# A change to a kernel

A Trainium2 kernel in raw Bass. Each change is traced through the code before it is run; then its result is given, and at the end why.

## The inputs

From the reference program:

~~~python
D_MODEL = 1024
BATCH = 1
SEQ = 512
DEPTH = 1
DEC_BATCH = 8
DEC_SEQ = 4
PAST_LEN = 256
PAGE_SIZE = 128
N_META = 16
EPS = 1e-6
D_FF = 2816
NH_M = 4
DH_M = D_MODEL // NH_M
D_M = NH_M * DH_M
CONV_W = 4
CHUNK_M = 64
NH_D = 8
DH_D = D_MODEL // (2 * NH_D)
DK_D = 2 * DH_D
DV_D = 2 * DH_D
D_D = NH_D * DV_D
ROT_DIM = DH_D // 4
ROPE_THETA = 500000.0
Q_BLOCK = 128
IN_WIDTHS = (D_M, D_M, NH_M, NH_M, NH_D * DK_D, NH_D * DK_D, D_D, D_MODEL, D_MODEL)
N_IN = sum(IN_WIDTHS)
kernel_name = "mlstm_diffattn_gated_hybrid_step"
~~~

The reference program's inputs, by name, type and shape:

~~~text
x_prompt: float32 [1, 512, 1024]
x_sample: float32 [8, 4, 1024]
cache_k: float32 [1, 20, 128, 8, 128]
cache_v: float32 [1, 20, 128, 8, 128]
page_table: int32 [8, 2]
state_C: float32 [1, 8, 4, 256, 256]
state_n: float32 [1, 8, 4, 256]
state_m: float32 [1, 8, 4]
state_conv: float32 [1, 8, 3, 1024]
meta_tokens: float32 [16, 1024]
ffn1_norm: float32 [1, 1024]
ffn1_w_gate: float32 [1, 1024, 2816]
ffn1_w_up: float32 [1, 1024, 2816]
ffn1_w_down: float32 [1, 2816, 1024]
mix_norm: float32 [1, 1024]
w_in: float32 [1, 1024, 7176]
conv_w: float32 [1, 4, 1024]
conv_b: float32 [1, 1024]
w_mq: float32 [1, 4, 256, 256]
w_mk: float32 [1, 4, 256, 256]
w_mv: float32 [1, 4, 256, 256]
b_igate: float32 [1, 4]
b_fgate: float32 [1, 4]
mlstm_norm: float32 [1, 4, 256]
lambda_q1: float32 [1, 64]
lambda_k1: float32 [1, 64]
lambda_q2: float32 [1, 64]
lambda_k2: float32 [1, 64]
subln: float32 [1, 128]
w_proj_a: float32 [1, 1024, 1024]
w_proj_b: float32 [1, 1024, 1024]
w_out: float32 [1, 1024, 1024]
ffn2_norm: float32 [1, 1024]
ffn2_w_gate: float32 [1, 1024, 2816]
ffn2_w_up: float32 [1, 1024, 2816]
ffn2_w_down: float32 [1, 2816, 1024]
final_norm: float32 [1024]
~~~

## The kernel

This version passes the check below. Parts that the changes do not touch are left out, as marked.

~~~python
from contextlib import ExitStack
import numpy as np
import concourse.bass as bass
from concourse import mybir
D = 1024
SEQ, NMETA, NB, DSEQ = 512, 16, 8, 4
PAST, PAGE = 256, 128
DFF = 2816
HM, DHM = 4, 256
HD, DHD = 8, 64
ROT, THETA = 16, 500000.0
EPS = 1e-6
LAMBDA_INIT = 0.2
NP_ = SEQ + NMETA
NS = NB * DSEQ
T = NP_ + NS
H2 = T // 2
DT = D // 128
# ... lines 19 to 26 left out
BLOCKS = [(0, 128), (128, 128), (256, 128), (384, 128), (512, 16), (NP_, NS)]
WOFF = [0, 528, 928, 1200, 1344, 1360]
EXT = 3 + NP_ + NB * 7
# ... lines 30 to 81 left out
def build(nc, ins, outs, const_ap):
# ... lines 83 to 89 left out
    with ctx:
        cursor = [16512]
        def at(name, shape, dt, offset=None):
            size = int(np.prod(shape[1:])) * 4
            if offset is None:
                offset = cursor[0]
                cursor[0] += (size + 31) // 32 * 32
            return nc.alloc_sbuf_tensor_at(name, shape, dt, offset=offset)
# ... lines 98 to 100 left out
        slots = cursor[0]
# ... lines 102 to 112 left out
        R = cursor[0]
        mlw = at("mlw", [128, 3, 2 * HM, DHM], f32, slots)
        kpage = at("kpage", [128, 2, 2, D], f32, slots)
        vpage = at("vpage", [128, 2, D], f32, slots + 16384)
        kout = at("kout", [128, 2, D], f32, slots)
        h_hi = at("h_hi", [128, FT, T], f32r, R)
        h_lo = at("h_lo", [128, FT, T], f32r, R + FT * T * 4)
        xtok = at("xtok", [112, 5, D], f32, R)
        vecs = at("vecs", [G_N, 128], f32, R + 5 * D * 4)
        lrow = at("lrow", [1, 4, DHD], f32, R + 5 * D * 4 + 512)
        lprod = at("lprod", [1, 4 * DHD], f32, R + 5 * D * 4 + 512 + 1024)
        TB4 = DT * T * 4
        RQ = R + EXT * DT * 4 + TB4
        E = at("E", [128, DT, EXT], f32, R)
        cc = at("cc", [128, DT, T], f32, R + EXT * DT * 4)
        qm = at("qm", [128, DT, T], f32, RQ)
        km = at("km", [128, DT, T], f32, RQ + TB4)
        RV = RQ + 2 * TB4
        vtok = at("vtok", [128, 6, D], f32, RV)
        RW = RV + 6 * D * 4
        rows = at("rows", [HM, 5, T], f32, RW)
        ktok = at("ktok", [128, 6, D], f32, R)
        P6 = at("P6", [128, 1392], f32, R + 6 * D * 4)
        tC = at("tC", [128, 2, T], f32, R + 6 * D * 4 + 5568)
        small2 = at("small2", [128, 512], f32, RW + 5 * T * 4)
# ... lines 138 to 141 left out
        gw_lo = at("gw_lo", [128, DT, 36], f32r, RQ + 2304)
        sconv = at("sconv", [24, D], f32, RQ + 4096)
        cvt = at("cvt", [128, DT, 27], f32, slots + 24576)
        cvo = at("cvo", [27, D], f32, slots + 24576 + 1024)
# ... lines 146 to 152 stand in the diff
        npo = at("npo", [1, D], f32, slots + 27648)
        assert slots + 27648 + 4096 <= slots_end
        hm_hi = at("hm_hi", [128, DT, T], f32r, R)
        hm_lo = at("hm_lo", [128, DT, T], f32r, R + TB4)
# ... lines 157 to 159 left out
        Pat = [at(f"Pat{i}", [128, 2, NP_], f32, R + 2 * TB4 + 2 * NP_ * 4 * i if i < 2 else slots + 24576)
# ... lines 161 to 163 left out
        Qbd = at("Qbd", [128, NB, HD, 64], f32, R + 2 * TB4)
# ... lines 165 to 169 left out
        KT = [[at(f"KT{b}{i}", [128, 4, PAST + NS], f32, o) for i, o in enumerate(where)] for b, where in
              enumerate(((slots + 24576, slots + 24576 + KT4), (R - 256 - 3 * T * 4, RW + 3328)))]
        assert slots + 24576 + 2 * KT4 <= slots_end and KT4 <= 3 * T * 4 and 3328 + KT4 <= 5 * T * 4
# ... lines 173 to 178 left out
        ps = ctx.enter_context(nc.psum_tensor("ps", [128, 8, 512], f32))
# ... lines 180 to 194 left out
        dec8 = small2[0:NB, 208:212]
        nT = small2[:, 244:308].rearrange("p (k s) -> p k s", k=2)
        qs = at("qs", [128, DT, NS], f32, slots + 31744)
# ... lines 198 to 201 left out
        def sem(name):
            return ctx.enter_context(nc.semaphore(name))
# ... lines 204 to 208 left out
        ring_full, ring_act, ring_dve = sem("ring_full"), sem("ring_act"), sem("ring_dve")
        evac = [sem(f"evac{s}") for s in range(2)]
        tile_hi, tile_lo, om_prod = sem("tile_hi"), sem("tile_lo"), sem("om_prod")
        act_step, dve_step = sem("act_step"), sem("dve_step")
# ... lines 213 to 258 left out
        def product(pe, p, j, s, bank, x_hi, x_lo, k0=0, first=True, last=True):
            pe.wait_ge(lo_done[s], j + (p.before + 1))
            for half in range(2):
                cols = slice(half * H2, (half + 1) * H2)
                for k in range(p.nk):
                    for a, (w, x) in enumerate(((w_hi, x_hi), (w_hi, x_lo), (w_lo, x_hi))):
                        mm = pe.matmul(ps[:, bank + half, 0:H2], w[s][:, k, :], x[:, k0 + k, cols],
# ... lines 266 to 268 left out
        def two(bank):
            return ps[:, bank:bank + 2, 0:H2]
        def tok(t):
            return t.rearrange("p (b n) -> p b n", b=2)
# ... lines 273 to 279 left out
        STAGES = ["load", "norm1", "up1", "down1", "norm2", "xm", "project", "states", "heads", "om",
                  "a_qkv", "rotary", "attend", "sample", "subln", "b", "out", "norm3", "up2", "down2", "last"]
        def begin(eng, name):
            for s in (pe_stage, act_stage, dve_stage):
                eng.wait_ge(s, STAGES.index(name))
        def end(eng, s):
# ... lines 286 to 293 stand in the diff
            "subln": ["a"] * HD,
            "last": ["a", "d", "a", "d", "a"],
        }
        jobs, first_job = [], {}
        for key, who in RING.items():
            first_job[key] = len(jobs)
            jobs += who
        def ring_bank(n):
            return 2 * (n % 4)
        def score_job(b):
# ... lines 304 to 309 stand in the diff
            if n >= 4:
                ring_done(pe, n - 4)
        def ring_wait(eng, n):
            eng.wait_ge(ring_full, n + 1)
            return ring_bank(n)
        def wide(bank, rows_, cols):
            return ps[0:rows_, bank:bank + 2, :].rearrange("p b n -> p (b n)")[:, 0:cols]
        in_x, in_small = sem("in_x"), sem("in_small")
# ... lines 318 to 324 stand in the diff
        st_c = sem("st_c")
        ones_ready, lam_row, lam_exp, lam_neg = sem("ones_ready"), sem("lam_row"), sem("lam_exp"), sem("lam_neg")
        sq_ready, sq_used, rstd_ready = sem("sq_ready"), sem("sq_used"), sem("rstd_ready")
        xt_ready, xhi_ready, xlo_done = sem("xt_ready"), sem("xhi_ready"), sem("xlo_done")
        gw_zero, ghi, glo, gates_full, gates_read = (sem("gw_zero"), sem("ghi"), sem("glo"), sem("gates_full"),
                                                     sem("gates_read"))
        xs_ready, cvt_ready, conv_ready, c_ready = sem("xs_ready"), sem("cvt_ready"), sem("conv_ready"), sem("c_ready")
        row_arg, row_fun, m_ready = sem("row_arg"), sem("row_fun"), sem("m_ready")
        qs_ready, kwb_ready = sem("qs_ready"), sem("kwb_ready")
        ct_full, ct_ready, cu_full, c_new, iq_full = sem("ct_full"), sem("ct_ready"), sem("cu_full"), sem("c_new"), sem("iq_full")
# ... lines 335 to 347 left out
        pairs = [(h, b) for h in range(HM) for b in range(NB)]
        block = ctx.enter_context(nc.Block())
        @block.sync
        def _(sp):
            xp = ins["x_prompt"][0]
            sp.dma_start(con[:, :], const_ap[:, 0:C_N]).then_inc(in_c, 16)
            sp.dma_start(xtok[0:16, 0, :], ins["meta_tokens"]).then_inc(in_x, 16)
# ... lines 355 to 358 left out
            sp.dma_start(xtok[80:112, 4, :], ins["x_sample"].rearrange("b t d -> (b t) d")).then_inc(in_x, 16)
# ... lines 360 to 363 left out
            sp.dma_start(vecs[G_CW:G_CW + 32, :],
                         ins["conv_w"][0].rearrange("j (i p) -> (j i) p", p=128)).then_inc(in_small, 16)
            sp.dma_start(vecs[G_ML:G_ML + 8, :],
                         ins["mlstm_norm"][0].rearrange("h (i p) -> (h i) p", p=128)).then_inc(in_small, 16)
            sp.dma_start(vecs[G_SUB:G_SUB + 1, :], ins["subln"]).then_inc(in_small, 16)
            for i, name in enumerate(("lambda_q1", "lambda_k1", "lambda_q2", "lambda_k2")):
                sp.dma_start(lrow[0:1, i, :], ins[name]).then_inc(in_small, 16)
            with nc.allow_non_contiguous_dma(reason="a few words"):
                sp.dma_start(bgate[:, 0:1], ins["b_igate"].rearrange("a h -> h a")).then_inc(in_small, 16)
                sp.dma_start(bgate[:, 1:2], ins["b_fgate"].rearrange("a h -> h a")).then_inc(in_small, 16)
                sp.dma_start(m0row, ins["state_m"][0].rearrange("b h -> h b")).then_inc(in_small, 16)
# ... lines 375 to 392 left out
            sp.dma_start(sconv[:, :], ins["state_conv"][0].rearrange("b j d -> (b j) d")).then_inc(in_sc, 16)
            sp.dma_start(page_sb[0:1, :], ins["page_table"].rearrange("b g -> (b g)").unsqueeze(0)).then_inc(in_page, 16)
            begin(sp, "project")
            for i, name in enumerate(("w_mv", "w_mq", "w_mk")):
                sp.dma_start(mlw[:, i, :, :], ins[name][0].rearrange("h (k p) n -> p (h k) n", p=128)).then_inc(in_mlw, 16)
# ... lines 398 to 406 left out
            sp.dma_start(nst[:, :, :], ins["state_n"][0]).then_inc(in_n, 16)
            sp.dma_start(nrow[:, :], ins["state_n"][0].rearrange("b h d -> (b h) d")).then_inc(in_n, 16)
# ... lines 409 to 427 left out
            for i in range(4):
                sp.wait_ge(st_state[i], 16 * len(pairs) // 4)
# ... lines 430 to 435 left out
            sp.dma_start(trig[:, :, :], const_ap[:, C_COS:C_ALL].rearrange("p (c t) -> p c t", c=2)).then_inc(in_trig, 16)
            stream(p_qkv)
            for part in range(2):
                for i, (t0, n) in enumerate(BLOCKS):
                    ring_done(sp, first_job["rotary"] + 16 + 6 * part + i)
                    if part == 0:
                        dst = v_prompt[0, 0, t0:t0 + n] if i < 5 else v_sample[0].rearrange("b t h d -> (b t) h d")
                        sp.dma_start(dst.rearrange("t h d -> t (h d)"), vtok[0:n, i, :]).then_inc(stored, 16)
# ... lines 444 to 450 left out
            def page(b, g):
                return bass.ds(sp.value_load(page_sb[0:1, 2 * b + g:2 * b + g + 1], min_val=0, max_val=N_POOL - 1), 1)
            def load_k(b):
                if b >= 2:
                    sp.wait_ge(ring_full, score_job(b - 2) + 4)
                for g in range(2):
# ... lines 457 to 467 stand in the diff
            load_k(2)
            for b in range(1, NB):
                if b + 2 < NB:
                    load_k(b + 2)
# ... lines 472 to 477 left out
            for t in range(5):
# ... lines 479 to 481 left out
                elif t < 4:
# ... lines 483 to 488 left out
        def _(pe):
            def transpose(out, in_, k):
                return pe.transpose(out, in_, con[0:k, C_ID:C_ID + k])
            def transpose8(n, in_of, nt, k=128):
                for i in range(DT):
                    mm = transpose(ps[0:nt, ring_bank(n) + i // 4, 128 * (i % 4):128 * (i % 4) + 128], in_of(i), k)
                mm.then_inc(ring_full, 1)
# ... lines 496 to 527 left out
            for i in range(DT):
# ... lines 529 to 532 left out
                mm.then_inc(ring_full, 1)
# ... lines 534 to 538 left out
            pe.matmul(ps[:, ring_bank(DT) + 1, 0:1], ones[0:1, :], lam2[:, 2:3], start=True, stop=True).then_inc(ring_full, 1)
# ... lines 540 to 570 left out
            mm.then_inc(ring_full, 1)
            n += 1
            pe.wait_ge(in_mlw, 48)
            for blk, (t0, nt) in enumerate(BLOCKS):
# ... lines 575 to 583 left out
                mm.then_inc(ring_full, 1)
# ... lines 585 to 591 left out
            for blk, (t0, nt) in enumerate(BLOCKS):
                for w, r in enumerate((1, 0)):
                    transpose(ps[0:nt, ring_bank(n), 8 * blk + 4 * w:8 * blk + 4 * w + 4], rows[:, r, t0:t0 + nt], HM)
            transpose(ps[0:NB, ring_bank(n), 64:68], wlast, HM)
# ... lines 596 to 598 left out
            mm.then_inc(ring_full, 1)
            n += 1
            for i in range(DT):
                h, m = i // 2, i % 2
                pe.wait_ge(c_ready, 2 * h + 2)
                for w in range(2):
                    ring_free(pe, n)
                    for half in range(2):
                        for k in range(2):
                            mm = pe.matmul(ps[:, ring_bank(n) + half, 0:H2],
                                           mlw[:, 1 + w, 2 * h + k, 128 * m:128 * m + 128],
                                           cc[:, 2 * h + k, half * H2:(half + 1) * H2], start=k == 0, stop=k == 1)
                    mm.then_inc(ring_full, 1)
                    n += 1
            ring_done(pe, n - 1)
            for blk, (t0, nt) in enumerate(BLOCKS):
                ring_free(pe, n)
                transpose8(n, lambda i: km[:, i, t0:t0 + nt], nt)
                n += 1
            end(pe, pe_stage)
            begin(pe, "states")
            pe.wait_ge(in_n, 32)
            for k in range(2):
                mm = transpose(ps[:, ring_bank(n), 32 * k:32 * k + 32], nrow[:, 128 * k:128 * k + 128], NS)
# ... lines 623 to 628 stand in the diff
                    pe.wait_ge(ct_ready, n - 1)
                for vt in range(2):
                    for kt in range(2):
                        c0 = kt * DHM + vt * 128
                        mm = transpose(ps[:, n % 2, c0:c0 + 128], Cb[:, n % 4, vt, 128 * kt:128 * kt + 128], 128)
                mm.then_inc(ct_full, 1)
                if n >= 2:
                    pe.wait_ge(c_new, n - 1)
                if b == 0:
# ... lines 638 to 653 stand in the diff
            mm.then_inc(nn_full, 1)
            for h in range(HM):
                if h >= 1:
# ... lines 657 to 663 stand in the diff
                mm.then_inc(cf_full, 1)
            pe.wait_ge(n_new, 1)
            for half in range(2):
                for blk in range(5):
                    nt = BLOCKS[blk][1]
                    mm = pe.matmul(ps[0:1, 4 + half, :], ones[0:nt, 0:1],
                                   ktok[0:nt, blk, 512 * half:512 * half + 512], start=blk == 0, stop=blk == 4)
# ... lines 671 to 673 left out
            for h in range(HM):
# ... lines 675 to 684 left out
                def score(out, blk, q0, nq):
                    t0, nt = BLOCKS[blk]
                    for k in range(2):
                        mm = pe.matmul(out, km[:, 2 * h + k, t0:t0 + nt], qm[:, 2 * h + k, q0:q0 + nq],
# ... lines 689 to 692 left out
                for blk in range(1, 6):
                    t0, nt = BLOCKS[blk]
# ... lines 695 to 742 left out
            for i in range(2 * DT):
# ... lines 744 to 747 left out
                mm.then_inc(ring_full, 1)
# ... lines 749 to 758 left out
            def scores(g):
# ... lines 760 to 769 left out
                for m in range(2):
# ... lines 771 to 778 left out
                    c0 = q0 if i < 4 else 248
# ... lines 780 to 821 left out
            def sample_scores(b):
                n = score_job(b)
                pe.wait_ge(in_k[b % 2], 32 * (b // 2 + 1))
                for g in range(2):
                    for q in range(2):
                        ring_free(pe, n)
                        for i in range(4):
                            hh = 4 * q + i
                            mm = transpose(ps[:, ring_bank(n), 128 * i:128 * i + 128],
                                           kpage[:, b % 2, g, 128 * hh:128 * hh + 128], 128)
                        mm.then_inc(ring_full, 1)
# ... lines 833 to 835 left out
                for hh in range(HD):
                    pe.matmul(ps[0:64, ring_bank(n), 0:PAST + NS], Qbd[:, b, hh, :], KT[b % 2][hh // 4][:, hh % 4, :],
                              start=hh == 0, stop=hh == HD - 1)
                pe.matmul(ps[0:64, ring_bank(n), PAST:PAST + NS], con[0:64, C_ID:C_ID + 64],
                          con[0:64, C_WM + 28 - 4 * b:C_WM + 60 - 4 * b], start=False, stop=True,
                          skip_group_check=True).then_inc(ring_full, 1)
            def sample_output(b):
# ... lines 843 to 846 left out
                    nk = 128 if g < 2 else NS
                    mm = pe.matmul(ps[0:nk, ring_bank(n), NS * g:NS * g + NS], Psm[:, b % 2, 128 * g:128 * g + nk],
                                   con[0:64, C_SA:C_SA + NS], start=True, stop=True)
                mm.then_inc(ring_full, 1)
# ... lines 851 to 861 stand in the diff
            for b in range(NB + 1):
                if b < NB:
                    sample_scores(b)
                if b >= 1:
# ... lines 866 to 869 left out
            for h in range(HD):
# ... lines 871 to 875 left out
                mm.then_inc(ring_full, 1)
# ... lines 877 to 901 left out
        def _(act):
            def copy(out, in_, scale=1.0):
                return act.activation(out, in_, ACT.Copy, scale=scale)
# ... lines 905 to 907 left out
            def norm(r, final=False):
# ... lines 909 to 913 left out
                act.activation(tok(rstd[:, :]), two(4), ACT.Ln, bias=con[:, C_EPS:C_EPS + 1],
                               scale=1.0 / D).then_inc(rstd_ready, 1)
                act.wait_ge(rstd_ready, 2 * r + 1)
                act.activation(rstd[:, :], rstd[:, :], ACT.Exp, scale=-0.5).then_inc(rstd_ready, 1)
                if not final:
                    for i in range(DT):
                        act.wait_ge(xt_ready, DT * r + i + 1)
                        copy(xn_hi[:, i, :], t2[i % 2][:, :]).then_inc(xhi_ready, 1)
            def gated(p, func, to_hi):
                act.activation(small[0:1, 60:61], con[0:1, 0:1], func)
                def body(j, q, jn):
# ... lines 925 to 927 left out
                    act.activation(tok(tA[:, :]), two(0), func).then_inc(evac[0], 1)
                    prepare(q, jn, 1)
                    if to_hi is not None:
                        act.wait_ge(evac[1], j + (p.ev0 + 1))
                        copy(dyn(to_hi, j), tok(tB[:, :])).then_inc(tile_hi, 1)
# ... lines 933 to 960 left out
            for i in range(DT):
                if jobs[i] == "a":
                    b = ring_wait(act, i)
                    copy(X[:, i, 0:448], ps[:, b, 0:448])
                    copy(X[:, i, 448:560], ps[:, b + 1, 0:112]).then_inc(ring_act, 1)
# ... lines 966 to 974 left out
            gated(up1, ACT.Silu, h_hi)
# ... lines 976 to 982 left out
            copy(gw_hi[:, :, :], gw[:, :, :]).then_inc(ghi, 1)
            end(act, act_stage)
            begin(act, "xm")
            def xm_out(j):
                e = E[:, bass.ds(j * 2, 1), :].rearrange("p o n -> p (o n)")
                copy(e[:, 3:3 + H2], ps[:, 0, 0:H2])
                copy(e[:, 3 + H2:3 + NP_], ps[:, 1, 0:NP_ - H2])
                copy(e[:, 3 + NP_:EXT].rearrange("p (b s) -> p b s", s=7)[:, :, 3:7],
                     ps[:, 1, NP_ - H2:H2].rearrange("p (b t) -> p b t", t=DSEQ)).then_inc(evac[0], 1)
            plain(p_xm, xm_out)
            end(act, act_stage)
            begin(act, "project")
            n = first_job["project"]
# ... lines 996 to 1000 left out
            act.activation(rows[:, 0, :], rows[:, 0, :], ACT.Exp).then_inc(row_fun, 1)
            act.activation(wrow, wrow, ACT.Exp).then_inc(row_fun, 1)
            for m in range(1, 8):
                if jobs[n + m] == "a":
# ... lines 1005 to 1016 stand in the diff
            copy(nT, ps[:, b, 0:64].rearrange("p (k s) -> p k s", k=2)).then_inc(ring_act, 1)
            for n in range(len(pairs)):
                act.wait_ge(ct_full, n + 1)
                if n >= 2:
                    act.wait_ge(iq_full, n - 1)
                copy(CT[:, n % 2, :, :].rearrange("p a b -> p (a b)"), ps[:, n % 2, :]).then_inc(ct_ready, 1)
            act.wait_ge(iq_full, len(pairs))
            copy(inter.rearrange("p i s -> p (i s)"), ps[:, 6, 0:256])
            for h in range(HM):
# ... lines 1026 to 1028 left out
                copy(cpo[:, :, :].rearrange("p a b -> p (a b)"), ps[:, 7, :]).then_inc(c_fin, 1)
            end(act, act_stage)
            begin(act, "heads")
            for h in range(HM):
# ... lines 1033 to 1035 left out
                copy(tok(tA[:, :]), two(0)).then_inc(bc_ready, 1)
                act.wait_ge(bc_full, 2 * h + 2)
                act.activation(tok(rstd[:, :]), two(0), ACT.Exp).then_inc(bc_ready, 1)
# ... lines 1039 to 1054 left out
            def om_body(j, q, jn):
                for s in range(2):
# ... lines 1057 to 1059 left out
                    act.activation(tok(t2[s][:, :]), two(2 * s), ACT.Sigmoid).then_inc(evac[s], 1)
                    act.wait_ge(om_prod, j * 2 + (s + 1))
                    copy(dyn(hm_hi, j * 2 + s), tok(t2[s][:, :])).then_inc(ohi_ready, 1)
# ... lines 1063 to 1067 left out
            plain(p_qkv, lambda j: copy(dyn(qkv, j * 2), two(0)).then_inc(evac[0], 1))
            end(act, act_stage)
            begin(act, "rotary")
            for m in range(12):
                n = first_job["rotary"] + 16 + m
                if jobs[n] == "a":
                    blk = m % 6
                    nt = BLOCKS[blk][1]
                    b = ring_wait(act, n)
                    if m >= 8:
                        act.wait_ge(st_k[blk % 2], 16 * (blk // 2))
                    copy(vtok[0:nt, blk, :] if m < 6 else kout[0:nt, blk % 2, :], wide(b, nt, D)).then_inc(ring_act, 1)
            end(act, act_stage)
            begin(act, "attend")
            for g in range(5 * HD + 3):
# ... lines 1083 to 1099 left out
                if g >= 3 and (g - 3) % 5 == 4:
# ... lines 1101 to 1103 left out
                    copy(qkv[:, h, SPLIT:NP_], ps[:, 7, 0:NP_ - SPLIT]).then_inc(o_ready, 1)
            end(act, act_stage)
            begin(act, "sample")
            for b in range(NB):
                n = score_job(b)
                for g in range(2):
                    bank = ring_wait(act, n + 2 * g)
                    copy(KT[b % 2][0][:, :, 128 * g:128 * g + 128],
                         ps[:, bank, :].rearrange("p (h n) -> p h n", h=4)).then_inc(ring_act, 1)
                act.wait_ge(smax_ready, b + 1)
                if b >= 2:
                    act.wait_ge(ring_full, value_job(b - 2) + 1)
                c = 3 * (b % 2)
                act.activation(Psm[:, b % 2, :], ps[0:64, ring_bank(n + 4), 0:PAST + NS], ACT.Exp,
                               bias=srm[:, c:c + 1], accum_out=srm[:, c + 1:c + 2]).then_inc(ring_act, 1)
            end(act, act_stage)
            begin(act, "subln")
            for h in range(HD + 1):
                if h < HD:
                    if h >= 2:
                        act.wait_ge(ring_full, first_job["subln"] + h - 1)
                    act.activation(t2[h % 2][:, :], qkv[:, h, :], ACT.Square).then_inc(osq_ready, 1)
                if h >= 1:
                    m = h - 1
                    bank = ring_wait(act, first_job["subln"] + m)
                    if m >= 1:
                        act.wait_ge(on_ready, m)
                    act.activation(tok(rstd[:, :]), two(bank), ACT.Ln, bias=con[:, C_EPS:C_EPS + 1],
                                   scale=1.0 / 128).then_inc(ring_act, 1)
# ... lines 1133 to 1135 left out
                    copy(o_hi[:, m, :], qkv[:, m, :]).then_inc(xhi_ready, 1)
# ... lines 1137 to 1156 left out
            for t in range(5):
                n = first_job["last"] + t
                if jobs[n] == "a":
                    copy(xtok[:, t, :], wide(ring_wait(act, n), 112, D)).then_inc(ring_act, 1)
        @block.vector
        def _(v):
            steps = [0]
            def link(ins_):
                steps[0] += 1
                ins_.then_inc(dve_step, 1)
                v.wait_ge(dve_step, steps[0])
# ... lines 1168 to 1186 left out
            def up(p, lo_of):
                def body(j, q, jn):
# ... lines 1189 to 1192 left out
                    v.tensor_tensor(tok(tB[:, :]), two(2), tok(tA[:, :]), ALU.mult).then_inc(evac[1], 1)
# ... lines 1194 to 1216 left out
            for i in range(DT):
                if jobs[i] == "d":
                    b = ring_wait(v, i)
                    v.tensor_copy(X[:, i, 0:448], ps[:, b, 0:448])
                    v.tensor_copy(X[:, i, 448:560], ps[:, b + 1, 0:112]).then_inc(ring_dve, 1)
# ... lines 1222 to 1229 left out
            b = ring_wait(v, DT)
# ... lines 1231 to 1233 left out
            v.scalar_tensor_tensor(mv, con[0:64, C_M1:C_M1 + 1], neglam[0:64, :], con[0:64, C_M0:C_M0 + 1],
                                   ALU.mult, ALU.add).then_inc(ring_dve, 1)
# ... lines 1236 to 1255 left out
            def xm_body(j, q, jn):
# ... lines 1257 to 1262 left out
                v.tensor_copy(e[:, 3 + NP_:EXT].rearrange("p (b s) -> p b s", s=7)[:, :, 3:7],
                              ps[:, 3, NP_ - H2:H2].rearrange("p (b t) -> p b t", t=DSEQ)).then_inc(evac[1], 1)
            loop(v, p_xm, xm_body)
            end(v, dve_stage)
            begin(v, "project")
            n = first_job["project"]
            r = [rows[:, i, :] for i in range(5)]
            v.wait_ge(gates_full, 1)
            v.tensor_scalar(tok(r[4]), ps[0:4, 4:6, 0:H2], bgate[:, 0:1], None, ALU.add).then_inc(gates_read, 1)
            v.tensor_copy(tok(r[0]), ps[32:36, 4:6, 0:H2]).then_inc(gates_read, 1)
# ... lines 1273 to 1278 stand in the diff
            def sam(x):
                return x[:, NP_:T].rearrange("p (b t) -> p b t", t=DSEQ)
            v.wait_ge(gates_read, 2)
            link(v.tensor_scalar(r[0], r[0], bgate[:, 1:2], None, ALU.add))
            link(v.tensor_scalar(r[1], r[0], 0.0, None, ALU.min))
            v.scalar_tensor_tensor(r[2], r[1], 2.0, r[0], ALU.mult, ALU.subtract).then_inc(row_arg, 1)
            link(v.memset(r[3], 1.0))
            v.memset(sam(r[3])[:, :, 0:1], 0.0)
            v.wait_ge(row_fun, 2)
            link(v.tensor_tensor(r[1], r[1], r[2], ALU.subtract))
            link(v.tensor_tensor_scan(r[0], r[3], r[1], 0.0, ALU.mult, ALU.add))
            link(v.tensor_tensor(r[1], r[4], r[0], ALU.subtract))
            v.tensor_copy(r[2], r[1])
            link(v.memset(r[3], 0.0))
            v.memset(sam(r[3])[:, :, 0:1], NEG)
            link(v.tensor_tensor(sam(r[2])[:, :, 0], sam(r[1])[:, :, 0], m0row, ALU.max))
            link(v.tensor_tensor_scan(r[4], r[3], r[2], 0.0, ALU.add, ALU.max))
            link(v.tensor_tensor(r[3], r[0], r[4], ALU.add))
            v.tensor_copy(mout[:, 0:1], r[3][:, NP_ - 1:NP_])
            v.tensor_copy(mout[:, 1:9], sam(r[3])[:, :, DSEQ - 1]).then_inc(m_ready, 1)
            v.tensor_scalar(r[2], r[4], -1.0, None, ALU.mult)
            v.tensor_tensor(wrow.rearrange("p (b t) -> p b t", t=DSEQ),
                            m0row.unsqueeze(2).to_broadcast([HM, NB, DSEQ]), sam(r[4]), ALU.subtract)
            v.tensor_scalar(r[0][:, 0:NP_], r[1][:, 0:NP_], r[4][:, NP_ - 1:NP_], None, ALU.subtract)
            v.tensor_tensor(sam(r[0]), sam(r[1]), sam(r[4])[:, :, DSEQ - 1:DSEQ].to_broadcast([HM, NB, DSEQ]),
# ... lines 1304 to 1321 stand in the diff
                    w = gcol[:, G_CW + 8 * j + i:G_CW + 8 * j + i + 1]
                    for k, o in enumerate(outs_):
                        x = E[:, i, j:j + NP_] if k == 0 else es[:, i, :, j:j + DSEQ]
                        if j == 0:
                            c = v.tensor_scalar(o, x, w, gcol[:, G_CB + i:G_CB + i + 1], ALU.mult, ALU.add)
                        else:
                            c = v.scalar_tensor_tensor(o, x, w, o, ALU.mult, ALU.add)
# ... lines 1329 to 1337 stand in the diff
                                wide(bank, nt, D).rearrange("p (h d) -> p h d", h=HM),
                                acol[0:nt, blk, 1, :].unsqueeze(2).to_broadcast([nt, HM, DHM]),
# ... lines 1340 to 1345 stand in the diff
            ring_done(v, first_job["states"])
            for h in range(HM):
                c = v.tensor_tensor(nqs[:, 2 * h:2 * h + 2, :].rearrange("p k (b t) -> p k b t", t=DSEQ),
                                    qs[:, 2 * h:2 * h + 2, :].rearrange("p k (b t) -> p k b t", t=DSEQ),
                                    nT.rearrange("p k (b h) -> p k b h", h=HM)[:, :, :, h:h + 1].to_broadcast([128, 2, NB, DSEQ]),
                                    ALU.mult)
            c.then_inc(qs_ready, 1)
            link(v.tensor_tensor(nst[:, :, :], nst[:, :, :], dec8.unsqueeze(2).to_broadcast([NB, HM, DHM]), ALU.mult))
            for n, (h, b) in enumerate(pairs):
# ... lines 1355 to 1361 stand in the diff
                v.wait_ge(cu_full, n + 1)
                st = Cb[:, n % 4, :, :].rearrange("p a b -> p (a b)")
                v.scalar_tensor_tensor(st, st, wbc[:, h, DSEQ * b + DSEQ - 1:DSEQ * b + DSEQ], ps[:, 2 + n % 2, :],
                                       ALU.mult, ALU.add).then_inc(c_new, 1)
            v.wait_ge(nn_full, 1)
            v.tensor_tensor(nst[:, :, :].rearrange("p h d -> p (h d)"), nst[:, :, :].rearrange("p h d -> p (h d)"),
                            wide(4, NB, D), ALU.add).then_inc(n_new, 1)
            v.wait_ge(nf_full, 1)
            v.tensor_copy(npo[:, :], wide(4, 1, D)).then_inc(n_fin, 1)
            end(v, dve_stage)
            begin(v, "heads")
            for h in range(HM):
# ... lines 1374 to 1376 left out
                for blk, (t0, nt) in enumerate(BLOCKS):
# ... lines 1378 to 1382 left out
                for blk, (t0, nt) in enumerate(BLOCKS):
# ... lines 1384 to 1386 left out
                link(c)
                for blk, (t0, nt) in enumerate(BLOCKS):
# ... lines 1389 to 1421 left out
            def om_body(j, q, jn):
                for s in range(2):
                    prepare(q, jn, s)
                    v.wait_ge(evac[s], j + (p_om.ev0 + 1))
                    v.tensor_tensor(tok(t2[s][:, :]), tok(t2[s][:, :]), dyn(qm, j * 2 + s), ALU.mult).then_inc(om_prod, 1)
# ... lines 1427 to 1432 left out
            def a_body(j, q, jn):
# ... lines 1434 to 1436 left out
                v.tensor_tensor(dyn(M, j), two(2), tok(tA[:, :]), ALU.mult).then_inc(evac[1], 1)
# ... lines 1438 to 1440 left out
            def qkv_body(j, q, jn):
# ... lines 1442 to 1444 left out
                v.tensor_copy(dyn(qkv, j * 2 + 1), two(2)).then_inc(evac[1], 1)
# ... lines 1446 to 1448 left out
            v.wait_ge(in_trig, 16)
            cos, sin = trig[:, 0, :], trig[:, 1, :]
            for i in range(2 * DT):
                bank = ring_wait(v, first_job["rotary"] + i)
                v.tensor_tensor(tok(t2[i % 2][:, :]), two(bank), tok(sin), ALU.mult).then_inc(ring_dve, 1)
                link(v.tensor_tensor(qkv[:, i, :], qkv[:, i, :], cos, ALU.mult))
                v.tensor_tensor(qkv[:, i, :], qkv[:, i, :], t2[i % 2][:, :], ALU.add).then_inc(rot_ready, 1)
            for m in range(12):
                n = first_job["rotary"] + 16 + m
                if jobs[n] == "d":
                    blk = m % 6
                    nt = BLOCKS[blk][1]
                    bank = ring_wait(v, n)
                    if m >= 8:
                        v.wait_ge(st_k[blk % 2], 16 * (blk // 2))
                    v.tensor_copy(vtok[0:nt, blk, :] if m < 6 else kout[0:nt, blk % 2, :], wide(bank, nt, D)).then_inc(ring_dve, 1)
# ... lines 1465 to 1516 left out
            for b in range(NB + 1):
# ... lines 1518 to 1523 left out
                if b < NB:
                    n = score_job(b)
                    for g in range(2):
                        bank = ring_wait(v, n + 2 * g + 1)
                        v.tensor_copy(KT[b % 2][1][:, :, 128 * g:128 * g + 128],
                                      ps[:, bank, :].rearrange("p (h n) -> p h n", h=4)).then_inc(ring_dve, 1)
                    bank = ring_wait(v, n + 4)
                    c = 3 * (b % 2)
                    v.reduce_max(srm[:, c:c + 1], ps[0:64, bank, 0:PAST + NS], AX.X, negate=True).then_inc(smax_ready, 1)
                if b >= 1:
                    n = value_job(b - 1)
                    bank = ring_wait(v, n)
                    v.tensor_copy(AT3[:, (b - 1) % 2, 0:2, :], ps[:, bank, 0:64].rearrange("p (g s) -> p g s", g=2))
                    v.tensor_copy(AT3[0:NS, (b - 1) % 2, 2, :], ps[0:NS, bank, 64:96]).then_inc(ring_dve, 1)
                    bank = ring_wait(v, n + 1)
                    v.tensor_copy(qkv[:, 0:DT, NP_ + 4 * b - 4:NP_ + 4 * b],
                                  ps[:, bank, 0:32].rearrange("p (h t) -> p h t", t=DSEQ)).then_inc(ring_dve, 1)
# ... lines 1541 to 1551 left out
            def b_body(j, q, jn):
# ... lines 1553 to 1556 left out
                v.tensor_tensor(tok(tB[:, :]), two(2), tok(tA[:, :]), ALU.mult).then_inc(tile_lo, 1)
                v.wait_ge(tile_lo, j * 2 + (p_b.lo0 + 1))
                v.tensor_tensor(tok(tB[:, :]), tok(tB[:, :]), dyn(M, j), ALU.add).then_inc(evac[1], 1)
# ... lines 1560 to 1566 left out
            def wo_body(j, q, jn):
                for s in range(2):
                    prepare(q, jn, s)
                    v.wait_ge(mm_done[s], j + (p_wo.before + 1))
                    v.tensor_tensor(dyn(X, j * 2 + s), two(2 * s), dyn(X, j * 2 + s), ALU.add).then_inc(evac[s], 1)
# ... lines 1572 to 1584 left out
            for t in range(5):
                n = first_job["last"] + t
                if jobs[n] == "d":
                    v.tensor_copy(xtok[:, t, :], wide(ring_wait(v, n), 112, D)).then_inc(ring_dve, 1)
# ... lines 1589 to 1610 left out
~~~

## The check

Each version is built for the chip and then run in the instruction-level simulator with its race detector on. The run must end, and the outputs must be finite and agree with the reference within bounds. A version can fail by a data race, a semaphore race, a deadlock, NaN or inf, wrong values, a read of memory that it has not written, or a refusal by the build. The simulator fills memory that was never written with NaN and refuses most reads of bytes that still belong to an earlier tile.

## Change 1, to the kernel above

~~~diff
--- before.py
+++ after.py
@@ -146,7 +146,7 @@
         xs = at("xs", [128, DT, NS], f32, slots + 24576 + 1024 + 4096)
         Cb = at("Cb", [128, 4, 2, DHM], f32, slots)
         CT = at("CT", [128, 2, 2, DHM], f32, slots + 8192)
-        kwb = at("kwb", [NS, NB, DHM], f32, slots + 12288)
+        kwb = at("kwb", [128, NB, DHM], f32, slots + 12288)
         nst = at("nst", [NB, HM, DHM], f32, slots + 20480)
         nrow = at("nrow", [NS, DHM], f32, slots + 24576)
         cpo = at("cpo", [128, 2, DHM], f32, slots + 25600)
@@ -286,8 +286,8 @@
             eng.drain().then_inc(s, 1)
         RING = {
             "load": ["a" if i % 2 else "d" for i in range(DT)] + ["d"],
-            "project": (["d"] + ["a", "a", "d", "a", "d", "a"] + ["a"] + ["d"]
-                        + ["a", "d"] * DT + ["d"] * 6),
+            "project": (["d"] + ["a"] * 6 + ["a"] + ["d"]
+                        + ["a", "a"] * DT + ["d"] * 6),
             "states": ["a"],
             "rotary": ["d"] * 16 + ["a", "d"] * 6,
             "sample": ["a", "d", "a", "d", "a"] + ["a", "d", "a", "d", "a", "d", "d"] * (NB - 1) + ["d", "d"],
@@ -304,6 +304,8 @@
             return first_job["sample"] + (7 * b - 2 if b else 0)
         def value_job(b):
             return first_job["sample"] + (7 * b + 10 if b < NB - 1 else 7 * NB - 2)
+        def v_pages(b):
+            return kpage[:, NB % 2, :, :] if b == NB - 1 else vpage
         def ring_done(eng, n):
             eng.wait_ge(ring_act if jobs[n] == "a" else ring_dve, jobs[:n + 1].count(jobs[n]))
         def ring_free(pe, n):
@@ -318,7 +320,8 @@
         in_g, in_mlw, in_page, in_sc = sem("in_g"), sem("in_mlw"), sem("in_page"), sem("in_sc")
         in_state = [sem(f"in_state{i}") for i in range(4)]
         in_k = [sem(f"in_k{i}") for i in range(2)]
-        in_v, in_n, in_trig = sem("in_v"), sem("in_n"), sem("in_trig")
+        in_v = [sem(x) for x in ("in_v", "in_v_last")]
+        in_n, in_trig = sem("in_n"), sem("in_trig")
         stored = sem("stored")
         st_state = [sem(f"st_state{i}") for i in range(4)]
         st_k = [sem(f"st_k{i}") for i in range(2)]
@@ -457,11 +460,13 @@
                     sp.dma_start(kpage[:, b % 2, g, :], ins["cache_k"][0][page(b, g)]
                                  .rearrange("o t h d -> (o t) (h d)")).then_inc(in_k[b % 2], 16)
             def load_v(b):
-                if b >= 1:
+                if b == NB - 1:
+                    sp.wait_ge(ring_full, score_job(b - 1) + 4)
+                elif b >= 1:
                     sp.wait_ge(ring_full, value_job(b - 1) + 2)
                 for g in range(2):
-                    sp.dma_start(vpage[:, g, :], ins["cache_v"][0][page(b, g)]
-                                 .rearrange("o t h d -> (o t) (h d)")).then_inc(in_v, 16)
+                    sp.dma_start(v_pages(b)[:, g, :], ins["cache_v"][0][page(b, g)]
+                                 .rearrange("o t h d -> (o t) (h d)")).then_inc(in_v[b == NB - 1], 16)
             load_k(0)
             load_k(1)
             load_v(0)
@@ -623,6 +628,15 @@
             mm.then_inc(ring_full, 1)
             ring_done(pe, n)
             pe.wait_ge(qs_ready, 1)
+            def state_q(n):
+                h, b = pairs[n]
+                pe.wait_ge(ct_ready, n + 1)
+                for vt in range(2):
+                    for kt in range(2):
+                        c0 = NS * (2 * h + vt) + DSEQ * b
+                        mm = pe.matmul(ps[:, 6, c0:c0 + DSEQ], CT[:, n % 2, kt, 128 * vt:128 * vt + 128],
+                                       qs[:, 2 * h + kt, DSEQ * b:DSEQ * b + DSEQ], start=kt == 0, stop=kt == 1)
+                mm.then_inc(iq_full, 1)
             for n, (h, b) in enumerate(pairs):
                 pe.wait_ge(in_state[n % 4], 16 * (n // 4 + 1))
                 if n >= 2:
@@ -638,16 +652,12 @@
                     pe.wait_ge(kwb_ready, h + 1)
                 for vt in range(2):
                     mm = pe.matmul(ps[:, 2 + n % 2, DHM * vt:DHM * vt + DHM],
-                                   vtok[0:NS, 5, DHM * h + 128 * vt:DHM * h + 128 * vt + 128],
+                                   vtok[:, 5, DHM * h + 128 * vt:DHM * h + 128 * vt + 128],
                                    kwb[:, b, :], start=True, stop=True)
                 mm.then_inc(cu_full, 1)
-                pe.wait_ge(ct_ready, n + 1)
-                for vt in range(2):
-                    for kt in range(2):
-                        c0 = NS * (2 * h + vt) + DSEQ * b
-                        mm = pe.matmul(ps[:, 6, c0:c0 + DSEQ], CT[:, n % 2, kt, 128 * vt:128 * vt + 128],
-                                       qs[:, 2 * h + kt, DSEQ * b:DSEQ * b + DSEQ], start=kt == 0, stop=kt == 1)
-                mm.then_inc(iq_full, 1)
+                if n >= 1:
+                    state_q(n - 1)
+            state_q(len(pairs) - 1)
             for half in range(2):
                 mm = pe.matmul(ps[0:NB, 4 + half, :], con[0:NS, C_BM:C_BM + NB],
                                ktok[0:NS, 5, 512 * half:512 * half + 512], start=True, stop=True)
@@ -657,7 +667,7 @@
                     pe.wait_ge(c_fin, h)
                 for vt in range(2):
                     for blk in range(5):
-                        nt = BLOCKS[blk][1]
+                        nt = 128
                         mm = pe.matmul(ps[:, 7, DHM * vt:DHM * vt + DHM],
                                        vtok[0:nt, blk, DHM * h + 128 * vt:DHM * h + 128 * vt + 128],
                                        ktok[0:nt, blk, DHM * h:DHM * h + DHM], start=blk == 0, stop=blk == 4)
@@ -851,11 +861,11 @@
                 n += 1
                 ring_free(pe, n)
                 ring_done(pe, n - 1)
-                pe.wait_ge(in_v, 32 * (b + 1))
+                pe.wait_ge(in_v[b == NB - 1], 32 * (b + 1 if b < NB - 1 else 1))
                 for hh in range(HD):
                     for g in range(3):
                         nk = 128 if g < 2 else NS
-                        w = vpage[:, g, 128 * hh:128 * hh + 128] if g < 2 else vtok[0:NS, 5, 128 * hh:128 * hh + 128]
+                        w = v_pages(b)[:, g, 128 * hh:128 * hh + 128] if g < 2 else vtok[0:NS, 5, 128 * hh:128 * hh + 128]
                         mm = pe.matmul(ps[:, ring_bank(n), DSEQ * hh:DSEQ * hh + DSEQ], w,
                                        AT3[0:nk, b % 2, g, DSEQ * hh:DSEQ * hh + DSEQ], start=g == 0, stop=g == 2)
                 mm.then_inc(ring_full, 1)
@@ -1005,12 +1015,17 @@
                     b = ring_wait(act, n + m)
                     nt = BLOCKS[m - 1][1] if m < 7 else 27
                     copy(vtok[0:nt, m - 1, :] if m < 7 else cvo[:, :], wide(b, nt, D)).then_inc(ring_act, 1)
-            for i in range(DT):
-                act.wait_ge(conv_ready, i + 1)
-                act.activation(cc[:, i, :], cc[:, i, :], ACT.Silu).then_inc(c_ready, 1)
-            for i in range(DT):
-                b = ring_wait(act, n + 9 + 2 * i)
-                copy(tok(qm[:, i, :]), two(b)).then_inc(ring_act, 1)
+            for h in range(HM + 1):
+                if h < HM:
+                    for i in (2 * h, 2 * h + 1):
+                        act.wait_ge(conv_ready, i + 1)
+                        act.activation(cc[:, i, :], cc[:, i, :], ACT.Silu).then_inc(c_ready, 1)
+                if h >= 1:
+                    for i in (2 * h - 2, 2 * h - 1):
+                        b = ring_wait(act, n + 9 + 2 * i)
+                        copy(tok(qm[:, i, :]), two(b)).then_inc(ring_act, 1)
+                        b = ring_wait(act, n + 10 + 2 * i)
+                        copy(tok(km[:, i, :]), two(b), DHM ** -0.5).then_inc(ring_act, 1)
             end(act, act_stage)
             begin(act, "states")
             b = ring_wait(act, first_job["states"])
@@ -1273,6 +1288,7 @@
             es = E[:, :, 3 + NP_:EXT].rearrange("p i (b s) -> p i b s", s=7)
             b = ring_wait(v, n)
             v.tensor_copy(es[:, :, :, 0:3], ps[:, b, 0:192].rearrange("p (i b j) -> p i b j", i=DT, j=3)).then_inc(ring_dve, 1)
+            v.memset(vtok[:, 4:6, :], 0.0)
             v.tensor_copy(xs[:, :, :].rearrange("p i (b t) -> p i b t", t=DSEQ), es[:, :, :, 3:7]).then_inc(xs_ready, 1)
             v.tensor_copy(cvt[:, :, 0:3], E[:, :, NP_:NP_ + 3])
             v.tensor_copy(cvt[:, :, 3:27].rearrange("p i (b j) -> p i b j", j=3), es[:, :, :, 4:7]).then_inc(cvt_ready, 1)
@@ -1304,18 +1320,6 @@
                             ALU.subtract).then_inc(row_arg, 1)
             v.wait_ge(m_ready, 1)
             v.tensor_scalar(r[3], r[3], -1.0, None, ALU.mult)
-            for m in range(1, 7):
-                if jobs[n + m] == "d":
-                    bank = ring_wait(v, n + m)
-                    nt = BLOCKS[m - 1][1]
-                    v.tensor_copy(vtok[0:nt, m - 1, :], wide(bank, nt, D)).then_inc(ring_dve, 1)
-            bank = ring_wait(v, n + 8)
-            a32 = small2[:, 0:48]
-            v.tensor_copy(a32[:, 0:32], ps[:, bank, 0:32])
-            v.tensor_copy(a32[0:16, 32:40], ps[0:16, bank, 32:40])
-            v.tensor_copy(a32[0:NS, 40:48], ps[0:NS, bank, 40:48])
-            v.tensor_copy(dec8, ps[0:NB, bank, 64:68])
-            v.tensor_copy(small2[:, 80:208], ps[:, bank + 1, 0:128]).then_inc(ring_dve, 1)
             for i in range(DT):
                 outs_ = (cc[:, i, 0:NP_], cc[:, i, NP_:T].rearrange("p (b t) -> p b t", t=DSEQ))
                 for j in range(4):
@@ -1329,9 +1333,16 @@
                     if j < 3:
                         link(c)
                 c.then_inc(conv_ready, 1)
-            for i in range(DT):
-                bank = ring_wait(v, n + 10 + 2 * i)
-                v.tensor_scalar(tok(km[:, i, :]), two(bank), DHM ** -0.5, None, ALU.mult).then_inc(ring_dve, 1)
+                if i == 3:
+                    bank = ring_wait(v, n + 8)
+                    a32 = small2[:, 0:48]
+                    v.tensor_copy(a32[:, 0:32], ps[:, bank, 0:32])
+                    v.tensor_copy(a32[0:16, 32:40], ps[0:16, bank, 32:40])
+                    v.tensor_copy(a32[0:NS, 40:48], ps[0:NS, bank, 40:48])
+                    v.tensor_copy(dec8, ps[0:NB, bank, 64:68])
+                    v.tensor_copy(small2[:, 80:208], ps[:, bank + 1, 0:128]).then_inc(ring_dve, 1)
+            v.wait_ge(ring_full, n + 25)
+            link(v.memset(ktok[:, 4, :], 0.0))
             for blk, (t0, nt) in enumerate(BLOCKS):
                 bank = ring_wait(v, n + 25 + blk)
                 v.tensor_tensor(ktok[0:nt, blk, :].rearrange("p (h d) -> p h d", h=HM),
@@ -1340,6 +1351,8 @@
                                 ALU.mult).then_inc(ring_dve, 1)
             end(v, dve_stage)
             begin(v, "states")
+            v.memset(kwb[32:64, :, :], 0.0)
+            v.memset(kwb[64:128, :, :], 0.0)
             link(v.tensor_tensor(qs[:, :, :].rearrange("p (h k) s -> p h k s", k=2),
                                  qm[:, :, NP_:T].rearrange("p (h k) s -> p h k s", k=2),
                                  wbc.unsqueeze(2).to_broadcast([128, HM, 2, NS]), ALU.mult))
@@ -1355,7 +1368,7 @@
                 if b == 0:
                     if h >= 1:
                         v.wait_ge(cu_full, NB * h)
-                    v.tensor_tensor(kwb[:, :, :],
+                    v.tensor_tensor(kwb[0:NS, :, :],
                                     ktok[0:NS, 5, DHM * h:DHM * h + DHM].unsqueeze(1).to_broadcast([NS, NB, DHM]),
                                     con[0:NS, C_BM:C_BM + NB].unsqueeze(2).to_broadcast([NS, NB, DHM]),
                                     ALU.mult).then_inc(kwb_ready, 1)
~~~

### Trace

1. The diff, in order.
 - `kwb` grows from `[NS, ...]` to 128 partitions, at the same offset `slots + 12288`.
 - `RING["project"]` gives jobs 1..6 and all sixteen q/k jobs to ACT.
 - `v_pages(b)` puts the V pages of b = 7 in `kpage[:, 0]`, and `in_v` becomes two semaphores.
 - `load_v` waits differently for b = 7.
 - `state_q` runs one pair late on PE (CT, bank 6, `iq_full`).
 - The state update contracts over 128 rows of `vtok[:, 5]` and `kwb`.
 - The final-state matmuls use nt = 128 on `vtok` and `ktok` block 4.
 - `sample_output` reads `v_pages(b)` and waits on the matching `in_v`.
 - ACT interleaves Silu with the q and k copies, the k copy carrying a scale.
 - DVE gains memsets of `vtok[:, 4:6]`, `ktok[:, 4]` and `kwb[32:128]`. The `a32` block moves into the conv loop at i == 3, and the vtok and km copies leave DVE.

2. `kwb` space. Per partition it takes 8 * 256 * 4 = 8192 bytes, from slots + 12288 to slots + 20480, where `nst` begins. `CT` ends at 8192 + 4096 = 12288. Both edges meet exactly. The new partitions 32..127 hold `mlw` bytes (0..24576) during "project". Could the memsets hit `mlw` while PE reads it? They come after `begin(v, "states")`, which waits for `pe_stage`, and PE reaches that after all its q/k matmuls. Closed. Starts 32 and 64 with 32 and 64 partitions are ordinary ranges.

3. Is every new `kwb` and `vtok` row written before PE reads it? `kwb[32:64]` and `kwb[64:128]` are zeroed, then `link(...)` on `qs` waits on DVE, then `kwb[0:NS]` is written with `.then_inc(kwb_ready, 1)`. PE holds `pe.wait_ge(kwb_ready, h + 1)` at b == 0. The Trainium skill's PSUM page states that VectorE's queue is strict FIFO, so the memsets precede that increment. Later heads rewrite rows 0..31 only, after `cu_full >= NB * h`, so the zeros stay. `vtok[32:128, 5]` comes from the project memset and is likewise ahead of `kwb_ready`. The products in the added rows are 0 * 0.

4. Memset of `vtok[:, 4:6]` against the ACT copies of `vtok[0:16, 4]` and `vtok[0:32, 5]` (jobs 5 and 6). The memset has no increment of its own, and job 0's `ring_dve` fires before it. Could ACT write block 4 first and be zeroed? ACT's loop over m follows `act.activation(rows[:, 0, :], rows[:, 0, :], ACT.Exp)` and the `wrow` Exp. The input of the first is the final `r[0]`, finished by DVE's second `row_arg` increment, well after the memset and several `link` calls. ACT's wait itself lies in omitted lines 996 to 1000, but the passing version needs it for the data. The order therefore follows: memset, `row_arg`, Exp, copy.

5. Older owners of those `vtok` bytes. T = 560, EXT = 587. RQ = R + 18784 + 17920 = R + 36704, and RV = R + 72544. Blocks 4 and 5 occupy R + 88928 to R + 97120. Among printed tenants `h_lo` covers this (R + 49280 to R + 98560), and the "project" `begin` follows its stage. `rows` starts at R + 97120, exactly after. No overlap with live data.

6. `ktok[:, 4]`: R + 16384 to R + 20480, over the tail of `E` and the start of `cc[:, 0]`. The wait is `ring_full >= n + 25`, so jobs up to n + 24 are full. The list is 1 + 6 + 1 + 1 + 16 = 25 entries before the six last, so n + 24 is the final k matmul. All PE reads of `cc`, and of `E` by earlier jobs, are over, and DVE's conv reads are covered by the same wait, through `conv_ready`, ACT's `c_ready` and PE's `ring_full`. The memset is wrapped in `link`, so the write of rows 0..15 follows it. Rows 16..127 hold zero when the nt = 128 matmuls read them; blocks 0..3 were full already.

7. Ring order in "project". ACT serves n+1..n+7, then for each i n+9+2i and n+10+2i: rising order, matching the counts in `ring_done`. DVE serves n, n+8, n+25...: also rising.
 Deadlock run:
 - PE job n+8 needs n+4 from ACT, and ACT's first loop reaches it.
 - Job n+9 needs `c_ready` 2: ACT Silu 0 and 1 after `conv_ready` 2.
 - ACT at h = 1 does Silu 2 and 3 (needs `conv_ready` 4), then waits for n+9..n+12.
 - Job n+12 needs n+8 read by DVE, which happens after `conv_ready` 4 is incremented, so DVE is not waiting for ACT's h = 1 copies.
 - Job n+13 needs `c_ready` 4, given before those copies, and n+9 done.
 - At h = 4 ACT only copies i = 6, 7, jobs n+21..n+24; `c_ready` 8 was given at h = 3.
 No cycle.

8. The moved `a32` block: bank of n+8 stays held, because n+12 waits for its `ring_dve`. `acol` is next read in the ktok loop, after many `link` calls in conv i = 4..7 and the linked memset. The k copy writes `km` with scale `DHM ** -0.5`, the old factor. PE's `ring_done(pe, n - 1)` now counts ACT's last k copy before the km transposes. Values and order hold.

9. Late `state_q`. n = 0: `ct_full` 1, `cu_full` 1. n = 1: `ct_full` 2, `cu_full` 2, then state_q(0) waits `ct_ready` 1 and gives `iq_full` 1. n = 2: waits `ct_ready` 1, gives `ct_full` 3, waits `c_new` 1, then state_q(1). ACT at n = 2 needs `iq_full` 1 before overwriting CT[0]: present. Middle n = 8: PE needs `kwb_ready` 2, and DVE needs `cu_full` 8, issued at n = 7. Last n = 31: ACT needs `iq_full` 30, from state_q(29) in trip 30; state_q(31) follows the loop with `ct_ready` 32. Does the delayed read meet DVE's update of `Cb`? It reads `CT`, not `Cb`, and `cu_full` of n follows n's transposes. Bank 6 groups each close before the next, and ACT reads it at `iq_full` 32. The inner `n` and `mm` are local to the function, and `cu_full` is attached before the call.

10. V pages of b = 7. Slot 0 was last used by K of b = 6. `ring_full >= score_job(6) + 4` means its four transpose jobs are complete, the same index rule as `load_k`. K of b = 7 sits in slot 1. `in_v[False]` is index 0, which counts 32 per b up to 224 for b = 6; `in_v[True]` is index 1 and is waited at 32. Could loads 6 and 7 in flight mix their counts, which the Trainium skill's DMA page warns against for a shared semaphore? They have separate semaphores. Loads b - 1 and b below 7 remain separated by `value_job(b - 1) + 2`. Indexing `kpage[:, 0, :, :]` gives `[128, 2, D]`, the shape of `vpage`.

11. What next overwrites slot 0? Lines 472 to 477 are left out, so any weight prefetch there cannot be checked from the print; the V load of b = 7 used `vpage` in the same area before. That is the one remaining exposure: an early writer waiting only for K's last transposes would collide.

12. Weighing. Every printed write, wait and count agrees, and no certain fault was met. The riskiest new access is the whole-block `vtok` memset beside ACT's partial writes, closed by the second `row_arg` increment ahead of ACT's copy loop. The reuse of `kpage` slot 0 closes by `score_job(b - 1) + 4` and its own semaphore. The forecast is a pass.

Verdict before the run: it passes the check (chance of passing: 88 in 100).

### Result

The version passed the check.

## Why change 1 passed

A near version failed with a data race:

~~~text
RaceCondition: Single-core race (core 0)
WRITE(ktok_81) without proper synchronization with prior op READ(cc_76) which is PE instruction #3768, but this WRITE is only synchronized with PE instructions through #3755.
Prior Instruction I-2329 :  PE Matmult wait:S[ring_dve]>=7 out=[dt.float32@ps_set+1024:[[4096, 128], [1, 280]]] in=[dt.float32@cc_76_set:[[4480, 128], [1, 280]], dt.float32@mlw_65_set+4224:[[6144, 128], [1, 128]]] start_tensor_calc=True stop_tensor_calc=False tile_size=(128, 128) tile_position=(0, 0) 
Current Instruction I-8147 : DVE Memset wait:S[conv_ready]>=8 out=[dt.float32@ktok_81_set+4096:[[6144, 128], [1, 1024]]] mode=Const constant=0  update:S[dve_step]++1
~~~

From that version to this one:

~~~diff
--- before.py
+++ after.py
@@ -321,5 +321,6 @@
         in_state = [sem(f"in_state{i}") for i in range(4)]
         in_k = [sem(f"in_k{i}") for i in range(2)]
-        in_v, in_n, in_trig = sem("in_v"), sem("in_n"), sem("in_trig")
+        in_v = [sem(x) for x in ("in_v", "in_v_last")]
+        in_n, in_trig = sem("in_n"), sem("in_trig")
         stored = sem("stored")
         st_state = [sem(f"st_state{i}") for i in range(4)]
@@ -466,5 +467,5 @@
                 for g in range(2):
                     sp.dma_start(v_pages(b)[:, g, :], ins["cache_v"][0][page(b, g)]
-                                 .rearrange("o t h d -> (o t) (h d)")).then_inc(in_v, 16)
+                                 .rearrange("o t h d -> (o t) (h d)")).then_inc(in_v[b == NB - 1], 16)
             load_k(0)
             load_k(1)
@@ -861,5 +862,5 @@
                 ring_free(pe, n)
                 ring_done(pe, n - 1)
-                pe.wait_ge(in_v, 32 * (b + 1))
+                pe.wait_ge(in_v[b == NB - 1], 32 * (b + 1 if b < NB - 1 else 1))
                 for hh in range(HD):
                     for g in range(3):
@@ -1341,5 +1342,5 @@
                     v.tensor_copy(dec8, ps[0:NB, bank, 64:68])
                     v.tensor_copy(small2[:, 80:208], ps[:, bank + 1, 0:128]).then_inc(ring_dve, 1)
-            v.wait_ge(conv_ready, DT)
+            v.wait_ge(ring_full, n + 25)
             link(v.memset(ktok[:, 4, :], 0.0))
             for blk, (t0, nt) in enumerate(BLOCKS):
~~~

The easiest place to break is `link(v.memset(ktok[:, 4, :], 0.0))`. `ktok` starts at R, so block 4 covers R + 16384 to R + 20480, while `cc` starts at R + 18784. The memset therefore overwrites 1696 bytes of `cc[:, 0]`, which PE reads for the q and k products of head 0.

The line that keeps it right is `v.wait_ge(ring_full, n + 25)`: every job through n + 24, the last k product, has then completed.

The near version had `v.wait_ge(conv_ready, DT)`. DVE itself raises that semaphore, so it orders nothing against PE. The message names this pair: a DVE Memset waiting on `S[conv_ready]>=8`, and a PE Matmult reading `cc_76_set`. Its weight offset 4224 and its wait `S[ring_dve]>=7` identify job n + 12, the k product for i = 1. DVE was synchronized with PE only through #3755; that read is #3768.

Before the change no memset of `ktok` stood there, and the `ktok` writes stood behind `ring_wait(v, n + 25 + blk)`. The deciding rule, from code and message: an engine's write over an aliased buffer that another engine reads needs a wait or an explicit drain from which the reader's completion follows.

On a chip. No chip run of this version is shown, and a pass in the simulator leaves that open.

The trace in hindsight. The forecast was right. Step 6 decided it: it found block 4 of `ktok` over the start of `cc[:, 0]`, counted 25 jobs before the last six and closed the overlap with `ring_full >= n + 25`. The near run confirms that this overlap is a real race without that wait. 

Step 4 rested partly on a wait in left-out lines, and step 11 left open a writer that the print does not show; for the simulator the pass settles both. Step 10's concern about one semaphore for two V loads in flight was not tested separately: the near run stopped at the `ktok` race.

To carry over. When a new memset covers a whole block of a buffer laid over another, compute the byte overlap and check that every reader's completion follows from the waits or drains before it; a semaphore that only the writing engine itself raises orders nothing against another engine.
